# A change to a kernel

A Trainium2 kernel in raw Bass. Each change is traced through the code before it is run; then its result is given, and at the end why.

## The inputs

From the reference program:

~~~python
D_MODEL = 1024
BATCH = 1
SEQ = 1024
DEPTH = 2
GRID_W = 64
CTX_LEN = 256
N_MIXERS = 2
D_RNN = 1024
RG_HEADS = 8
RG_BLOCK = D_RNN // RG_HEADS
RG_CONV = 4
RG_C = 8.0
POOL_WINDOWS = (2, 4, 8, 16)
N_POOL_GROUPS = len(POOL_WINDOWS)
POOL_GROUP = D_MODEL // N_POOL_GROUPS
D_FF = 3 * D_MODEL
FFN_CONV = 3
N_MOD = 6
N_RG_LAYERS = (DEPTH + 1) // 2
N_POOL_LAYERS = DEPTH // 2
EPS = 1e-6
kernel_name = "hybrid_rglru_pool_dit_trunk"
_drawn_inputs = setup_inputs
def setup_inputs(seed: int = 0) -> dict:
    key = jax.random.key(seed)
    ks = iter(jax.random.split(key, 32))
    f32 = jnp.float32
    def nrm(shape, scale):
        return jax.random.normal(next(ks), shape, f32) * scale
    a0 = jax.random.uniform(next(ks), (N_RG_LAYERS, 2, D_RNN), f32, 0.9, 0.999)
    return {
        "x": nrm((BATCH, SEQ, D_MODEL), 1.0),
        "c": nrm((BATCH, D_MODEL), 1.0),
        "ctx": nrm((BATCH, CTX_LEN, D_MODEL), 1.0),
        "c_ctx": nrm((D_MODEL,), 1.0),
        "ada_w": nrm((DEPTH, D_MODEL, N_MOD * D_MODEL), 0.5 * D_MODEL ** -0.5),
        "ada_b": nrm((DEPTH, N_MOD * D_MODEL), 0.01),
        "norm_pre_mix": 1.0 + nrm((DEPTH, D_MODEL), 0.05),
        "norm_post_mix": 1.0 + nrm((DEPTH, D_MODEL), 0.05),
        "norm_pre_ffn": 1.0 + nrm((DEPTH, D_MODEL), 0.05),
        "norm_post_ffn": 1.0 + nrm((DEPTH, D_MODEL), 0.05),
        "rg_w_in": nrm((N_RG_LAYERS, D_MODEL, 2 * D_RNN), D_MODEL ** -0.5),
        "rg_conv_w": nrm((N_RG_LAYERS, RG_CONV, D_RNN), RG_CONV ** -0.5),
        "rg_conv_b": nrm((N_RG_LAYERS, D_RNN), 0.01),
        "rg_gate_a_w": nrm((N_RG_LAYERS, 2, RG_HEADS, RG_BLOCK, RG_BLOCK), RG_BLOCK ** -0.5),
        "rg_gate_a_b": nrm((N_RG_LAYERS, 2, D_RNN), 0.01),
        "rg_gate_x_w": nrm((N_RG_LAYERS, 2, RG_HEADS, RG_BLOCK, RG_BLOCK), RG_BLOCK ** -0.5),
        "rg_gate_x_b": nrm((N_RG_LAYERS, 2, D_RNN), 0.01),
        "rg_lambda": jnp.log(a0) - jnp.log1p(-a0),
        "rg_w_out": nrm((N_RG_LAYERS, D_RNN, D_MODEL), D_RNN ** -0.5),
        "pool_w": nrm((N_POOL_LAYERS, N_POOL_GROUPS, POOL_GROUP, POOL_GROUP), POOL_GROUP ** -0.5),
        "pool_b": nrm((N_POOL_LAYERS, D_MODEL), 0.01),
        "pool_scale": 1.0 + nrm((N_POOL_LAYERS, D_MODEL), 0.1),
        "ffn_w_up": nrm((DEPTH, D_MODEL, 2 * D_FF), D_MODEL ** -0.5),
        "ffn_conv_w": nrm((DEPTH, FFN_CONV, D_FF), FFN_CONV ** -0.5),
        "ffn_conv_b": nrm((DEPTH, D_FF), 0.01),
        "ffn_w_down": nrm((DEPTH, D_FF, D_MODEL), D_FF ** -0.5),
    }
def setup_inputs(seed=0):
    import zlib
    import numpy as np
    out = dict(_drawn_inputs(seed))
    spreads = {}
    factors = {'ctx': 4.244,
     'norm_post_mix': 2.679,
     'norm_post_ffn': 2.917,
     'rg_conv_b': 6.093,
     'rg_gate_a_b': 39.289,
     'rg_gate_x_b': 23.543,
     'pool_b': 8.0,
     'ffn_conv_b': 8.0}
    for name, (base, spread) in spreads.items():
        noise = np.random.default_rng([zlib.crc32(name.encode()), seed]).standard_normal(out[name].shape)
        drawn = base * np.exp(spread * noise) if base else spread * noise
        out[name] = __import__('jax').numpy.asarray(drawn.astype(out[name].dtype))
    for name, factor in factors.items():
        out[name] = (out[name] * factor).astype(out[name].dtype)
    return out
~~~

## The kernel

This version passes the check below. Parts that the changes do not touch are left out, as marked.

~~~python
from contextlib import ExitStack
import concourse.bass as bass
from concourse import mybir
P = 128
D = 1024
T = 1024
NC_ = 256
KT = D // P
HF = 512
NH = 8
FJ = 3 * D // P
GW = 64
# ... lines 13 to 38 left out
def build_trunk(nc, xT, ctxT, params, ada, wA, wB, wC, gatew, poolw, poolcnt, ident_in, outT):
    with ExitStack() as top:
# ... lines 41 to 55 left out
        rawC, S1, rawA = sb("rawC", [P, D]), sb("S1", [P, T]), sb("rawA", [P, D])
        Y = sb("Y", [P, KT, T])
# ... lines 58 to 60 left out
        S = [sb("S0", [P, T]), S1]
# ... lines 62 to 96 left out
        Ub, V, F_hi, t1, U2, So_hi, So_lo, E = overlay(
            112, ("Ub", [P, T + 2]), ("V", [P, T]), ("F_hi", [P, T], F32R), ("t1", [P, HF]), ("U2", [P, HF]),
            ("So_hi", [P, 3 * HF], F32R), ("So_lo", [P, 3 * HF], F32R), ("E", [P, KT, P]))
        So_raw, = overlay(134 + 1 / 128, ("So_raw", [P, 3 * HF]))
        acc1, = overlay(124 + 1 / 128, ("acc1", [P, T]))
        E_first, = overlay(128 + 1 / 128, ("E_first", [P, KT, P]))
# ... lines 103 to 110 left out
                 [T3_raw[:, k] for k in range(4)], [V[:, 0:HF], V[:, HF:T], acc1[:, 0:HF], acc1[:, HF:T]])
        OPS = {"11": (W_hi["A"], W_lo["A"], 0), "12": (W_hi["A"], W_lo["A"], HF),
               "S3": (W_hi["B"], W_lo["B"], 0), "22": (W_hi["B"], W_lo["B"], HF),
               "S1": (So_hi, So_lo, 0), "S2": (So_hi, So_lo, HF), "S4": (So_hi, So_lo, 2 * HF)}
        AGAINST = {"11": (H_hi[:, 0:4, 0:HF], H_lo[:, 0:4, 0:HF]), "12": (H_hi[:, 4:8, 0:HF], H_lo[:, 4:8, 0:HF]),
                   "S4": (H_hi[:, 4:8, HF:T], H_lo[:, 4:8, HF:T]), "22": (T_hi[3], T_lo[3]),
                   "S1": (T_hi[0], T_lo[0]), "S2": (T_hi[1], T_lo[1]), "S3": (T_hi[2], T_lo[2])}
        PE_ORDER = ("11", "12", "S4", "S1", "S2", "S3", "22")
        READY_ORDER = ("11", "12", "S1", "S2", "S4", "S3", "22")
        READY_FIRST = ("S4", "S1", "11", "12", "S2", "S3", "22")
        MADE_ORDER = ("S1", "S2", "S3", "S4")
        ADDED = ("u0", "u2", "u1_part", "u1", "u3", "v1", "v0")
        def step_at(L, j):
            return UP * L + (j - 1)
        def nth(order, name, t):
            return len(order) * t + (order.index(name) + 1 - len(order))
        def done_at(name, t):
            return nth(PE_ORDER, name, t)
        def ready_at(name, t, first=False):
            return nth(READY_FIRST if first else READY_ORDER, name, t)
        def unit_at(s, L, j=0):
            return N_STD + (2 * L + j if s == "A" else L)
        def raw_at(s, L, j=0):
            if isinstance(j, int) and j < 2:
# ... lines 135 to 141 stand in the diff
            return nth(ADDED, name, t)
        OUT = {"11": 2, "12": 3, "S4": 6, "S1": 7, "S2": 2, "S3": 3, "22": 2}
        ZT_hi, ZT_lo = overlay(("ZT_hi", [P, KT, T], F32R), ("ZT_lo", [P, KT, T], F32R))
        band, cnt1, edge = overlay(96, ("band", [P, BAND_AT[-1]], F32R), ("cnt1", [P, T]),
                                   ("edge", [P, len(WINDOWS), 2, GW]))
        pool_w, spare = overlay(128 + 1 / 128, ("pool_w", [P, 2, D]), ("spare", [P, 2 * D], F32R))
        cc, cnt_row = overlay(145 + 1 / 128, ("cc", [P, 3, len(WINDOWS) * KT]), ("cnt_row", [P, P]))
        cnt3, = overlay(120 + 1 / 128, ("cnt3", [P, T]))
        cnt = (raw["C"][:], cnt1[:], Ub[:, 0:T], cnt3[:])
        ps = top.enter_context(nc.psum_tensor("ps", [P, 8, 512], F32))
        AB01, AB23, AB45, AB67 = (ps[:, b:b + 2, :] for b in (0, 2, 4, 6))
        par_full, ctx_full, const_full = sem("par_full"), sem("ctx_full"), sem("const_full")
        x_full = [sem(f"x_full{q}") for q in range(4)]
        res_full = [sem(f"res_full{q}") for q in range(4)]
        ada_first_full = [sem(f"ada_first_full{q}") for q in range(4)]
        e_full, e1_full = sem("ada_full"), sem("ada_unit1_full")
        raw_full = {s: sem(f"raw_full_{s}") for s in "ABC"}
        w_hi = {s: sem(f"w_hi_{s}") for s in "ABC"}
        w_ready = {s: sem(f"w_ready_{s}") for s in "ABC"}
        made, op_hi, op_ready, op_done = sem("combined"), sem("op_hi"), sem("op_ready"), sem("op_done")
        t_raw, t_hi, t_lo, t4_lo = sem("t_raw"), sem("t_hi"), sem("t_lo"), sem("t4_lo")
        t1_made, up_added = sem("t1_made"), sem("up_added")
        x_saved = [sem(f"x_saved{q}") for q in range(2)]
        last_full, lastw_hi, lastw_ready = sem("last_w_full"), sem("last_w_hi"), sem("last_w_ready")
# ... lines 166 to 173 left out
        ada_out, ada_added, coef_ready = sem("ada_out"), sem("ada_added"), sem("coef_ready")
# ... lines 175 to 192 left out
        u_evac, tap_done, conv_a, conv_done = sem("u_evac"), sem("tap_done"), sem("conv_a"), sem("conv_done")
        gelu_done, f_mul, f_hi, f_ready = sem("gelu_done"), sem("f_mul"), sem("f_hi"), sem("f_ready")
        d_done, d_added, d_copied = sem("d_done"), sem("d_added"), sem("d_copied")
# ... lines 196 to 207 left out
        def flat(banks):
            return banks.rearrange("p a b -> p (a b)")
# ... lines 210 to 258 left out
        def _(sp_):
# ... lines 260 to 270 left out
            def load_unit(e):
                if isinstance(e, int) and e < 4:
                    sp_.wait_ge(red_made, 4 * NH + (0, 0, 2, 1)[e])
                else:
                    sp_.wait_ge(red_made, 4 * NH + e - 2)
                    if isinstance(e, int) and e == 4:
                        sp_.wait_ge(ada_out, NH + 3)
                dst, full = (E_first, e1_full) if isinstance(e, int) and e in (1, 3) else (E, e_full)
                sp_.dma_start(dst[:], ada[48 + e].rearrange("p (k m) -> p k m", k=KT)).then_inc(full, 16)
# ... lines 280 to 289 left out
            for q in range(4):
                load_x(q, Y, x_full)
# ... lines 292 to 300 left out
            sp_.wait_ge(ada_out, 1)
# ... lines 302 to 311 left out
            with sp_.Fori(1, NH - 1) as hd:
# ... lines 313 to 323 left out
            for n in range(NH + 2, N_STD + 1):
                load_raw("A", n)
                load_raw("B", n)
                if n == NH + 4:
# ... lines 328 to 330 left out
                    load_unit(1)
                    load_unit(0)
# ... lines 333 to 350 left out
            def load_up(L, j):
                n = N_STD - REPEATED + FJ * L + j
                first = isinstance(j, int) and j == 2
                if first:
                    sp_.wait_ge(w_ready["A"], unit_at("A", L, 1) + 1)
                else:
                    sp_.wait_ge(made, made_at("S4", step_at(L, j - 1)))
                    if isinstance(j, int) and j == 3:
                        sp_.wait_ge(op_ready, ready_at("12", step_at(L, 2), True))
                sp_.dma_start(raw["A"][:], wA[n]).then_inc(raw_full["A"], 16)
                if first:
                    sp_.wait_ge(w_ready["B"], unit_at("B", L) + 1)
                else:
                    sp_.wait_ge(op_ready, ready_at("22", step_at(L, j - 1)))
                sp_.dma_start(raw["B"][:], wB[n]).then_inc(raw_full["B"], 16)
            def load_down(L, j):
                sp_.wait_ge(d_done, 8 * (FJ * L + j))
                sp_.dma_start(raw["C"][:], wC[FJ * L + j]).then_inc(raw_full["C"], 16)
            def ffn_loads(L, j):
                load_down(L, j - 1)
                if L == 0:
                    load_unit(2 * j)
                    load_unit(2 * j + 1)
                if not (isinstance(j, int) and j > FJ - 3):
                    load_up(L, j + 2)
            def ffn(L):
                save_x(2 * L, 0)
                if L == 0:
                    load_unit(3)
                    load_unit(2)
                save_x(2 * L, 1)
# ... lines 382 to 389 stand in the diff
                sp_.dma_start(raw["B"][:], wC[FJ * L + FJ - 1]).then_inc(last_full, 16)
                ffn_loads(L, FJ - 1)
                reload_x(L)
            ffn(0)
            sp_.wait_ge(ada_out, NH + 1 + FJ)
            sp_.dma_start(pool_w[:], poolw.rearrange("u p c -> p u c")).then_inc(poolw_full, 16)
            sp_.wait_ge(conv_done, FJ)
            sp_.wait_ge(lastw_ready, 1)
            sp_.dma_start(raw["B"][:], wB[N_STD - REPEATED + FJ]).then_inc(raw_full["B"], 16)
            for g in (1, 2, 3, 0):
                if g == 3:
                    sp_.wait_ge(d_done, 8 * FJ)
                sp_.dma_start(cnt[g], poolcnt[g:g + 1, :].to_broadcast([P, T])).then_inc(cnt_full[g], 16)
            sp_.dma_start(raw["A"][:], wA[N_STD - REPEATED + FJ]).then_inc(raw_full["A"], 16)
            load_second(1)
            load_extra(1)
            ffn(1)
            for h in range(2):
                for m in range(KT):
                    wait_new(sp_, 3, h, m)
                    sp_.dma_start(outT[:, m, hs(h)], X[:, m, hs(h)]).then_inc(out_done, 16)
            sp_.wait_ge(out_done, 16 * 2 * KT)
        @block.tensor
        def _(pe):
# ... lines 414 to 422 left out
            def ada_direct(out):
                pe.wait_ge(e_full, 32)
                pe.wait_ge(e1_full, 32)
                for i, tile in enumerate((E, E_first)):
                    for k in range(KT):
                        mm = pe.matmul(out[:, i:i + 1], tile[:, k], silu_c[:, k, 0:1], start=k == 0, stop=k == KT - 1)
                mm.then_inc(ada_out, 1)
# ... lines 430 to 446 left out
            def ada_columns(n_red, n, out):
# ... lines 448 to 450 left out
                mm.then_inc(ada_out, 1)
# ... lines 452 to 508 left out
            mm.then_inc(ada_out, 1)
            norm(0, 0)
            norm(0, 1)
            def head(hd, last=False):
# ... lines 513 to 519 left out
                for gi in range(4):
                    if gi == 0:
                        pe.wait_ge(rec_evac, hd + 1)
                    elif gi == 1:
                        pe.wait_ge(ada_added, hd + 1)
# ... lines 525 to 540 left out
            pe.wait_ge(ada_added, 1)
# ... lines 542 to 544 left out
            with pe.Fori(1, NH - 1) as hd:
# ... lines 546 to 574 left out
                pe.wait_ge(y_evac, m + 1 if m < 4 else m + 5)
                for k in range(KT):
                    if m == 0:
                        wait_gated(1, k)
                    if (m, k) == (1, 1):
                        pe.wait_ge(y_evac, KT)
                        ada_columns(4 * NH, 4, ps[:, 7, 0:4])
                    if (m, k) == (1, 3):
                        square_sums(1, 0)
                    if (m, k) == (1, 7):
                        spread(1, 0)
                    if (m, k) == (5, 5):
                        square_sums(2, 0)
                    if (m, k) == (6, 1):
                        spread(2, 0)
                    mm = product(s, k * P, [(ps[:, m % 4], H_hi[:, k, hs(1)], H_lo[:, k, hs(1)])],
                                 k == 0, k == KT - 1)
                mm.then_inc(unit_done[s], 1)
            def down(L, j):
                c = FJ * L + j
                first = isinstance(j, int) and j == 0
                pe.wait_ge(w_ready["C"], DN * L + j + 1)
                pe.wait_ge(f_ready, DN * L + j + 1)
                for m in range(KT):
# ... lines 599 to 608 stand in the diff
                            pe.wait_ge(ada_added, NH + 2 + j)
                    elif m == 2:
                        pe.wait_ge(up_added, added_at("v1", step_at(L, j + 1)))
                    else:
                        pe.wait_ge(d_added, d_count(L, 8 * c + m - 2))
                    b = (0, 4, 2)[m % 3] if first else (4, 0, 6)[m % 3]
                    product("C", m * P, [(ps[:, b + h], F_hi[:, hs(h)], F_lo[:, hs(h)]) for h in range(2)])\
                        .then_inc(d_done, 1)
            def down_last(L):
                c = FJ * (L + 1) - 1
                q = 3 + 4 * L
                bank = (6, 7, 0, 1, 4, 5)
                def half_tile(n, last):
                    h, m = divmod(n, KT)
                    s, hi, lo = ("A", W_hi["B"], W_lo["B"]) if last else ("C", F_hi, F_lo_last)
                    return product(s, m * P, [(ps[:, bank[n % 6]], hi[:, hs(h)], lo[:, hs(h)])], not last, last)
                pe.wait_ge(w_ready["C"], DN * (L + 1))
                pe.wait_ge(f_ready, DN * (L + 1))
                pe.wait_ge(d_added, d_count(L, 8 * (c - 1)))
                pe.wait_ge(up_added, added_at("v1", UP * (L + 1)))
                for n in range(6):
                    if n == 2 and L == 0:
                        pe.wait_ge(ada_added, NH + FJ)
                    half_tile(n, False)
                pe.wait_ge(lastw_ready, L + 1)
                pe.wait_ge(last_ready, 2 * L + 1)
                for n in range(6):
                    half_tile(n, True).then_inc(d_done, 1)
                for n in range(6, 2 * KT):
                    if n == KT:
                        pe.wait_ge(last_ready, 2 * L + 2)
                    pe.wait_ge(d_added, d_count(L, 8 * (c - 1) + n - 5))
                    half_tile(n, False)
                    half_tile(n, True).then_inc(d_done, 1)
# ... lines 643 to 645 left out
                        square_sums(q, 0)
                    if n == 11:
                        spread(q, 0)
                square_sums(q, 1)
                spread(q, 1)
            def quarter(name, t, first=False):
                hi, lo, at = OPS[name]
                right = AGAINST[name]
                pe.wait_ge(op_ready, ready_at(name, t, first))
                for k in range(KT // 2):
                    if first and name == "22":
                        pe.wait_ge(t4_lo, 4 * (t // UP) + k + 1)
                    elif first and name in MADE_ORDER[:3]:
                        pe.wait_ge(t_lo, 12 * (t // UP) + 4 * MADE_ORDER.index(name) + k + 1)
                    for w, part in ((hi, 0), (hi, 1), (lo, 0)):
                        mm = pe.matmul(ps[:, OUT[name]], w[:, at + k * P:at + k * P + P], right[part][:, k],
                                       start=k == 0 and w is hi and part == 0,
                                       stop=k == KT // 2 - 1 and w is lo)
                mm.then_inc(op_done, 1)
            def ffn_step(L, j):
                t, c = step_at(L, j), FJ * L + j
                static = isinstance(j, int)
                first, last = static and j == 2, static and j == FJ - 1
# ... lines 669 to 682 stand in the diff
                quarter("S1", t, first)
                pe.wait_ge(t1_made, t)
                quarter("S2", t, first)
                pe.wait_ge(up_added, added_at("u0", t))
                quarter("S3", t, first)
                pe.wait_ge(up_added, added_at("u2", t))
                quarter("22", t, first)
                if not last:
                    down(L, j - 1)
            def first_pair(L, h):
                a, b, c = ("A", AB01), ("B", AB45), ("C", AB23)
                joint = 6 if h else 0 if L == 0 else KT
                order = [(u, k) for k in range(joint) for u in (a, b)]
                order += [(u, k) for u in (a, b) for k in range(joint, KT)]
                order += [(c, k) for k in range(KT)]
                for (s, banks), k in order:
                    if k == 0 and s == "C":
                        pe.wait_ge(extra_ready, L + 2)
                        if L == 0:
                            pe.wait_ge(y_evac, 2 * KT)
                    elif k == 0:
                        pe.wait_ge(w_ready[s], unit_at(s, L) + 1)
                    wait_h(pe, 2 + 2 * L, h, k)
                    if (L, h, s) == (0, 0, "A"):
                        if k == 0:
                            pe.wait_ge(y_evac, KT + 5)
                        if k == 3:
                            square_sums(1, 1)
                        if k == 7:
                            spread(1, 1)
                    mm = product(s, k * P, [piece(banks, H_hi, H_lo, k, h)], k == 0, k == KT - 1)
                    if h == 1 and k == KT - 1:
                        mm.then_inc(extra_done if s == "C" else unit_done[s], 1)
            def ffn(L):
                first_pair(L, 0)
                if L == 0:
                    pe.wait_ge(cols_full, 16)
# ... lines 720 to 734 stand in the diff
                    ffn_step(L, j)
                ffn_step(L, FJ - 1)
                down_last(L)
            ffn(0)
            norm(4, 0)
            def z_tile(i):
                b = 2 * (i % 3)
                if i == 0:
                    pe.wait_ge(poolw_full, 16)
                if i >= 3:
                    pe.wait_ge(zt_lo, i - 2)
                for g in range(4):
                    if i % 4 == 0:
                        pe.wait_ge(tile_affine, 2 * i + 2 * g + 2)
                    for k in range(2):
                        c = (g % 2) * 512 + k * 256
                        mm = pe.matmul(ps[:, b + g // 2, (g % 2) * 256:(g % 2) * 256 + 256],
                                       Y[:, 2 * g + k, i * P:i * P + P], pool_w[:, g // 2, c:c + 256],
                                       start=k == 0, stop=k == 1)
                mm.then_inc(z_done, 1)
            def window_sums(n):
                h, mt = n // KT, BOX_TILES[n]
                g, out = mt // 2, ps[:, n % 4]
# ... lines 758 to 801 left out
        def _(act):
# ... lines 803 to 808 left out
            def round_down(L, j):
                n = DN * L + j
                act.wait_ge(raw_full["C"], 16 * n + 16)
                if not (isinstance(n, int) and n == 0):
                    act.wait_ge(d_done, 8 * (FJ * L + j))
                A(W_hi["C"][:], raw["C"][:], ACT.Copy).then_inc(w_hi["C"], 1)
            def round_op(name, L, j):
                t = step_at(L, j)
                dst, _, at = OPS[name]
                if name in ("S1", "S2", "S4"):
                    act.wait_ge(made, made_at(name, t))
                    src, src_at = So_raw, at
                else:
                    s = "A" if name[0] == "1" else "B"
                    src, src_at = raw[s], at
                    act.wait_ge(raw_full[s], 16 * raw_at(s, L, j) + 16)
                    if name == "S3":
                        act.wait_ge(made, made_at("S3", t))
                    if isinstance(j, int) and j == 2:
                        act.wait_ge(unit_done[s], unit_at(s, L, 1) + 1)
                    else:
                        act.wait_ge(op_done, done_at(name, t - 1))
                A(dst[:, at:at + HF], src[:, src_at:src_at + HF], ACT.Copy).then_inc(op_hi, 1)
            def square(q, h, p, src, scale=1.0, bias=0.0):
# ... lines 833 to 835 left out
                elif q in (4, 6):
# ... lines 837 to 840 left out
                elif p < 2:
                    if q:
                        act.wait_ge(ssq_done[1], q)
                elif p >= 4:
# ... lines 845 to 850 left out
            def fill_h(i, L, ffn_part, h, ks=range(KT)):
                for k in ks:
                    act.wait_ge(x_scaled, 16 * i + 8 * h + k + 1)
                    c = 48 * L + 24 * ffn_part + k
                    if k % 2 == 0:
                        A(H_hi[:, k, hs(h)], Y[:, k, hs(h)], ACT.Identity, bias=M[:, c:c + 1]).then_inc(h_hi, 1)
                    else:
                        A(Y[:, k, hs(h)], Y[:, k, hs(h)], ACT.Identity, bias=M[:, c:c + 1]).then_inc(affine_made, 1)
                        act.wait_ge(affine_made, AFFINE_BASE[i] + 4 * h + k // 2 + 1)
                        A(H_hi[:, k, hs(h)], Y[:, k, hs(h)], ACT.Copy).then_inc(h_hi, 1)
# ... lines 861 to 872 left out
            for h in range(2):
                for m in range(KT):
                    act.wait_ge(x_full[m // 2], 16)
                    square(0, h, m, Y[:, m, hs(h)])
# ... lines 877 to 885 left out
            def gated_hi(h, k):
                act.wait_ge(gy_made, k + 1)
                A(H_hi[:, k, hs(h)], Y[:, k, hs(h)], ACT.Copy).then_inc(h_hi, 1)
            def head(hd, last=False):
# ... lines 890 to 894 left out
                A(rec[:, 2 + LAT:2 + TA], flat(ps[:, 1:3, :]), ACT.Copy).then_inc(rec_evac, 1)
# ... lines 896 to 901 left out
                for gi in range(4):
# ... lines 903 to 908 left out
                    A(dst[:, LAT:TA], flat(ps[:, b + 1:b + 3, :]), ACT.Sigmoid, bias=col(name, d * NH + hd))\
# ... lines 910 to 933 left out
                A(Y[:, hd], flat(AB67), ACT.Gelu_apprx_tanh).then_inc(g_made, 1)
# ... lines 935 to 942 left out
            with act.Fori(1, NH - 1) as hd:
# ... lines 944 to 965 left out
            for m in range(KT):
                act.wait_ge(out0_done, m + 1)
                square(1, 0, m, ps[:, m])
                A(Y[:, m, hs(0)], ps[:, m], ACT.Copy).then_inc(y_evac, 1)
# ... lines 970 to 975 left out
            def fill_ffn(L, h, ks=range(KT)):
                act.wait_ge(coef_ready, 2 + 2 * L)
                fill_h(1 + 2 * L, L, 1, h, ks)
            for m in range(KT):
# ... lines 980 to 988 left out
                if m < 5:
                    A(Y[:, m, hs(1)], ps[:, m % 4], ACT.Copy).then_inc(y_evac, 1)
                if m == KT - 1:
                    fill_ffn(0, 0, (6, 7))
                    round_hi(s, n + 1)
                    for e in (5, 6):
                        A(Y[:, e, hs(1)], ps[:, e % 4], ACT.Copy).then_inc(y_evac, 1)
# ... lines 996 to 1008 left out
            def round_t(L, n):
                for k in range(KT // 2):
                    act.wait_ge(t_raw, 16 * L + (0, 8, 4, 12)[n] + k + 1)
# ... lines 1012 to 1023 left out
                    act.wait_ge(up_added, added_at("u2", t - 1))
                A(t1[:], ps[:, OUT["11"]], ACT.Copy).then_inc(t1_made, 1)
            def copy_u(L, j, banks):
                if j:
                    act.wait_ge(extra_done, L + 1)
                else:
                    act.wait_ge(unit_done["A"], unit_at("A", L) + 1)
                if FJ * L + j:
                    act.wait_ge(conv_done, FJ * L + j)
                A(Ub[:, 1:T + 1], flat(banks), ACT.Copy).then_inc(u_evac, 1)
                act.wait_ge(u_evac, 2 * L + j + 1)
                if j:
                    act.wait_ge(f_mul, DN * L + j)
                tap(L, j)
            def round_f(L, j):
                act.wait_ge(f_mul, DN * L + j + 1)
                A(F_hi[:], S[1][:], ACT.Copy).then_inc(f_hi, 1)
            def ffn_first(L):
                round_second(L)
                copy_u(L, 0, AB01)
                round_t(L, 0)
                gelu(L, 0)
                round_t(L, 2)
                round_f(L, 0)
# ... lines 1048 to 1061 stand in the diff
                    round_op(name, L, 2)
            def copy_down(L, m):
                act.wait_ge(d_done, 8 * FJ * L + m + 1)
                A(Y[:, m], flat((AB01, AB45, AB23)[m % 3]), ACT.Copy).then_inc(d_copied, 1)
            def ffn_step(L, j):
                t = step_at(L, j)
                static = isinstance(j, int)
                last = static and j == FJ - 1
                round_f(L, j - 1)
                copy_p1(t)
                round_down(L, j - 1)
                if not last:
                    round_op("11", L, j + 1)
                    round_op("12", L, j + 1)
                    round_op("S1", L, j + 1)
                else:
                    act.wait_ge(last_full, 16 * L + 16)
                    act.wait_ge(op_done, done_at("12", t))
                    A(W_hi["A"][:], raw["B"][:], ACT.Copy).then_inc(lastw_hi, 1)
                act.wait_ge(up_added, added_at("u1", t))
                act.wait_ge(f_mul, DN * L + j)
                tap(L, j)
                if not last:
                    round_op("S2", L, j + 1)
                    round_op("S4", L, j + 1)
                    round_op("S3", L, j + 1)
                    round_op("22", L, j + 1)
# ... lines 1089 to 1096 left out
            def ffn(L):
# ... lines 1098 to 1100 left out
                with act.Fori(3, FJ - 1) as j:
                    ffn_step(L, j)
                ffn_step(L, FJ - 1)
                for n in range(2 * KT):
                    act.wait_ge(d_added, d_count(L, 8 * (FJ * (L + 1) - 2) + n + 1))
                    square(q, n // KT, n % KT, Y[:, n % KT, hs(n // KT)])
# ... lines 1107 to 1113 left out
            def affine(h):
                for k in range(KT):
                    act.wait_ge(x_scaled, 32 + 8 * h + k + 1)
                    A(Y[:, k, hs(h)], Y[:, k, hs(h)], ACT.Identity, bias=M[:, 48 + k:49 + k])\
                        .then_inc(tile_affine, 1)
            def z_hi(i):
                act.wait_ge(z_done, i + 1)
                A(ZT_hi[:, i], flat((AB01, AB23, AB45)[i % 3]), ACT.Copy).then_inc(zt_hi, 1)
# ... lines 1122 to 1137 left out
            act.wait_ge(d_done, 8 * FJ)
# ... lines 1139 to 1141 left out
            for n in range(2 * KT):
                h, mt = n // KT, BOX_TILES[n]
                act.wait_ge(pool_evac, n + 1)
                square(5, h, n % KT, Y[:, mt, hs(h)], col("pool_scale", mt), pbs[:, mt:mt + 1])
                A(Y[:, mt, hs(h)], Y[:, mt, hs(h)], ACT.Identity, scale=col("pool_scale", mt),
# ... lines 1147 to 1162 left out
        def _(pool):
# ... lines 1164 to 1170 left out
            def lo_of_odd(i, h, ks=range(1, KT, 2)):
                for k in ks:
                    pool.wait_ge(h_hi, H_BASE[FILL[i]] + 8 * h + k + 1)
                    TT(H_lo[:, k, hs(h)], Y[:, k, hs(h)], H_hi[:, k, hs(h)].bitcast(F32), ALU.subtract)\
# ... lines 1175 to 1192 left out
            def add_odd(i, h, ms):
                for m in ms:
# ... lines 1195 to 1199 left out
                    TT(X[:, m, hs(h)], X[:, m, hs(h)], Y[:, m, hs(h)], ALU.add).then_inc(x_new[1], 1)
            def combine(name, L, j):
# ... lines 1202 to 1204 left out
                dst, a, b, op, before = {
                    "S1": (S1_, B1, B2, ALU.add, None), "S2": (S2_, S1_, A1, ALU.subtract, "S1"),
                    "S3": (B1, A1, B1, ALU.subtract, "S1"), "S4": (S4_, A2, S2_, ALU.subtract, "S2")}[name]
# ... lines 1208 to 1238 left out
            def gated_lo(h, k):
                pool.wait_ge(h_hi, gated_at(h, k))
                TT(H_lo[:, k, hs(h)], Y[:, k, hs(h)], H_hi[:, k, hs(h)].bitcast(F32), ALU.subtract)\
# ... lines 1242 to 1258 left out
            with pool.Fori(1, NH - 1) as hd:
# ... lines 1260 to 1285 left out
            def lo_of_op(name, L, j):
                t = step_at(L, j)
                hi, lo, at = OPS[name]
                if name in ("S1", "S2", "S4"):
                    src = So_raw[:, at:at + HF]
                    if name != "S4":
                        pool.wait_ge(made, made_at("S2" if name == "S1" else "S4", t))
# ... lines 1293 to 1296 left out
            def ffn_first(L):
                lo_of_unit("A", unit_at("A", L, 1))
                combine("S1", L, 2)
# ... lines 1300 to 1303 left out
                combine("S4", L, 2)
# ... lines 1305 to 1337 left out
            def ffn(L):
                ffn_first(L)
                ffn_step(L, 2)
                with pool.Fori(3, FJ - 1) as j:
# ... lines 1342 to 1351 left out
            pool.wait_ge(ada_out, NH + 1 + FJ)
# ... lines 1353 to 1397 left out
        def _(dve):
# ... lines 1399 to 1433 left out
            def ada_sum(p, i):
                dve.wait_ge(ada_out, NH + 1 + p)
# ... lines 1436 to 1440 left out
            def ada_quad(hd):
# ... lines 1442 to 1444 left out
                for k in range(KT):
# ... lines 1446 to 1452 left out
                    else:
                        dve.wait_ge(ada_out, hd + 1)
                        STT(red[:], rows, s_k, total, ALU.mult, ALU.add).then_inc(red_made, 4)
            def add_ada_bias(out, first, n, count):
                dve.wait_ge(ada_out, count)
                TT(M[:, bass.ds(first, n)], out, col("ada_b", first, n), ALU.add).then_inc(ada_added, 1)
# ... lines 1459 to 1468 left out
            def scale_tiles(i, q, h, src, fill=True, ks=range(KT)):
                dve.wait_ge(rb_done[h], q + 1)
                for k in ks:
                    STT(Y[:, k, hs(h)], src[:, k, hs(h)], cA[:, i, k:k + 1], ps[:, rb_bank(q, h)],
                        ALU.mult, ALU.mult).then_inc(x_scaled, 1)
                    if fill and k % 2:
# ... lines 1475 to 1477 left out
                        STT(H_lo[:, e, hs(h)], Y[:, e, hs(h)], M[:, c:c + 1], H_hi[:, e, hs(h)].bitcast(F32),
                            ALU.add, ALU.subtract).then_inc(h_ready[0], 1)
            def gate_tiles(i, q, h, ms):
                dve.wait_ge(rb_done[h], q + 1)
                for m in ms:
                    STT(Y[:, m, hs(h)], Y[:, m, hs(h)], cG[:, i, m:m + 1], ps[:, rb_bank(q, h)],
                        ALU.mult, ALU.mult).then_inc(y_scaled, 1)
                    if m % 2:
# ... lines 1486 to 1490 left out
                        TT(X[:, m - 1, hs(h)], X[:, m - 1, hs(h)], Y[:, m - 1, hs(h)], ALU.add)\
# ... lines 1492 to 1550 left out
            dve.wait_ge(ada_out, 1)
            first = ps[:, 2, 0:2 * ADA0].rearrange("p (m v) -> p m v", v=2)
            TT(M[:, 0:ADA0], first[:, :, 0], col("ada_b", 0, ADA0), ALU.add)
            TT(Mc[:], first[:, :, 1], col("ada_b", 0, ADA0), ALU.add).then_inc(ada_added, 1)
            dve.wait_ge(ada_added, 1)
# ... lines 1556 to 1564 left out
            scale_tiles(0, 0, 0, Y)
            scale_tiles(0, 0, 1, Y)
# ... lines 1567 to 1591 left out
            def combine(hd):
# ... lines 1593 to 1596 left out
                TT(Y[:, hd], Y[:, hd], TH[0][:, LAT:TA], ALU.mult).then_inc(gy_made, 1)
            def gated_lo(h, k):
                dve.wait_ge(h_hi, gated_at(h, k))
                TT(H_lo[:, k, hs(h)], Y[:, k, hs(h)], H_hi[:, k, hs(h)].bitcast(F32), ALU.subtract)\
                    .then_inc(gated_dve, 1)
            def head(hd, last=False):
# ... lines 1603 to 1608 left out
                if last:
                    dve.wait_ge(ada_added, NH)
# ... lines 1611 to 1614 left out
                if not last:
                    convolve(hd + 1)
                    add_ada_bias(ps[:, 3, 0:4], ADA0 + 4 * hd, 4, hd + 2)
# ... lines 1618 to 1626 left out
            with dve.Fori(1, NH - 1) as hd:
# ... lines 1628 to 1630 left out
            add_ada_bias(ps[:, 7, 0:4], ADA0 + 4 * (NH - 1), 4, NH + 1)
            dve.wait_ge(ada_added, NH + 1)
            gates(1, 0, 1).then_inc(coef_ready, 1)
            norm_scale(1, 0)
            ada_sum(0, 1)
            dve.wait_ge(coef_ready, 2)
            gate_tiles(0, 1, 0, range(KT))
            chain_sums(2, 0, range(1, KT))
            chain_sums(1, 1, range(1, 4))
            norm_scale(2, 0)
            chain_sums(1, 1, (4,))
            scale_tiles(1, 2, 0, X, ks=range(6))
            chain_sums(1, 1, (5, 6))
            scale_tiles(1, 2, 0, X, ks=(6, 7))
            dve.wait_ge(sq_made[1], 16)
            dve.tensor_copy(Y[:, KT - 1, hs(1)], ps[:, 3]).then_inc(y_evac, 1)
            norm_scale(1, 1)
            ada_sum(0, 0)
            dve.wait_ge(y_evac, 2 * KT)
            gate_tiles(0, 1, 1, range(KT))
            chain_sums(2, 1, range(1, chain_end(2, 1)))
            norm_scale(2, 1)
            scale_tiles(1, 2, 1, X)
            def add_down(L, j):
                for m in range(KT):
# ... lines 1656 to 1664 stand in the diff
                coefs(2, 1, 0)
                coefs(3, 1, 1)
                shift_steps(1)
                gates(2, 1, 0)
                gates(3, 1, 1).then_inc(coef_ready, 1)
                dve.wait_ge(coef_ready, 4)
                dve.wait_ge(cols_step, 1)
                TS(cc[:, 2], cc[:, 1], ROUNDER, None, ALU.add).then_inc(cols_step, 1)
                dve.wait_ge(cols_step, 2)
                TS(cc[:, 0], cc[:, 2], -ROUNDER, -1.0, ALU.add, ALU.mult).then_inc(cols_ready, 1)
            def add_down_last(L):
                i, q = 1 + 2 * L, 3 + 4 * L
                for n in range(2 * KT):
                    h, m = divmod(n, KT)
                    dve.wait_ge(d_done, 8 * (FJ * (L + 1) - 2) + n + 1)
                    TT(Y[:, m, hs(h)], Y[:, m, hs(h)], ps[:, (6, 7, 0, 1, 4, 5)[n % 6]], ALU.add)\
                        .then_inc(d_added, 1)
                    if n == 3 and L == 0:
                        ada_sum(FJ - 1, 1)
                    if n == 9 and L == 0:
                        later_coefs()
                    if n in (3, 5, 7):
                        even_sum(q, 0, n - 1)
# ... lines 1688 to 1710 left out
            def right_raws(L):
# ... lines 1712 to 1716 left out
                for k in range(half):
                    minus(T_raw[0][k], Y[:, k, hs(1)], Y[:, k, hs(0)]).then_inc(t_raw, 1)
                dve.wait_ge(x_saved[1], 64 * (L + 1))
                for k in range(half):
                    if k == 2:
                        taps(L, 0)
                    if k % 2:
                        minus(T_raw[2][k], Y[:, k + half, hs(1)], Y[:, k, hs(1)]).then_inc(t_raw, 1)
                    else:
                        STT(T_raw[2][k], Y[:, k + half, hs(1)], dM[:, k:k + 1], Y[:, k, hs(1)],
                            ALU.add, ALU.subtract).then_inc(t_raw, 1)
                gated(L, 0)
                dve.wait_ge(x_saved[0], 64 * (L + 1))
                for k in range(half):
                    dve.wait_ge(t_raw, 16 * L + half + k + 1)
                    if k % 2:
                        TT(T_raw[1][k], T_raw[2][k], Y[:, k, hs(0)], ALU.add).then_inc(t_raw, 1)
                    else:
                        STT(T_raw[1][k], Y[:, k, hs(0)], M[:, a + k:a + k + 1], T_raw[2][k],
                            ALU.add, ALU.add).then_inc(t_raw, 1)
                for k in range(half):
                    dve.wait_ge(t_raw, 16 * L + 2 * half + k + 1)
                    if k % 2:
                        minus(T_raw[3][k], T_raw[1][k], Y[:, k + half, hs(0)]).then_inc(t_raw, 1)
                    else:
                        c = a + k + half
# ... lines 1743 to 1750 stand in the diff
            def conv_left(L, j):
                c = FJ * L + j
                dve.wait_ge(tap_done, c + 1)
                STT(S[0][:], Ub[:, 0:T], col("ffn_conv_w", 72 * L + j), S[0][:], ALU.mult, ALU.add)\
                    .then_inc(conv_a, 1)
            def conv_right(L, j):
                c = FJ * L + j
                dve.wait_ge(conv_a, c + 1)
                STT(S[0][:], Ub[:, 2:T + 2], col("ffn_conv_w", 72 * L + 48 + j), S[0][:], ALU.mult, ALU.add)\
                    .then_inc(conv_done, 1)
            def taps(L, j):
                conv_left(L, j)
                conv_right(L, j)
            def gated(L, j):
                dve.wait_ge(gelu_done, FJ * L + j + 1)
                if isinstance(j, int) and j < 2:
                    if j:
                        dve.wait_ge(unit_done["A"], unit_at("A", L, 1) + 1)
                        dve.wait_ge(d_done, 8 * (FJ * L + j))
                    else:
                        dve.wait_ge(unit_done["B"], unit_at("B", L) + 1)
                    TT(S[1][:], S[0][:], flat(AB67 if j else AB45), ALU.mult).then_inc(f_mul, 1)
                else:
                    dve.wait_ge(d_done, 8 * (FJ * L + j))
                    dve.wait_ge(up_added, added_at("v0", step_at(L, j)))
                    TT(S[1][:], S[0][:], V[:], ALU.mult).then_inc(f_mul, 1)
            def ffn_first(L):
                if L == 0:
                    dve.wait_ge(cols_made, 1)
# ... lines 1780 to 1796 stand in the diff
                first, last = static and j == 2, static and j == FJ - 1
                p = {name: ps[:, OUT[name]] for name in OPS}
                u_0, u_1 = Ub[:, 1:HF + 1], Ub[:, HF + 1:T + 1]
                if not first:
                    conv_right(L, j - 1)
                if L == 0 and not first:
                    ada_sum(j - 1, 1)
                gated(L, j - 1)
                dve.wait_ge(op_done, done_at("12", t))
                dve.wait_ge(t1_made, t)
                TT(u_0, t1[:], p["12"], ALU.add).then_inc(up_added, 1)
                if L == 0:
                    if not first:
                        add_ada_bias(ps[:, 0, 0:2], 46 + 2 * j, 2, NH + 1 + j)
                    ada_sum(j, 0)
                dve.wait_ge(op_done, done_at("S2", t))
                TT(U2[:], t1[:], p["S2"], ALU.add).then_inc(up_added, 1)
                dve.wait_ge(up_added, added_at("u2", t))
                dve.wait_ge(op_done, done_at("S1", t))
                TT(u_1, U2[:], p["S1"], ALU.add).then_inc(up_added, 1)
                dve.wait_ge(up_added, added_at("u1_part", t))
                dve.wait_ge(op_done, done_at("S4", t))
                TT(u_1, u_1, p["S4"], ALU.add).then_inc(up_added, 1)
                dve.wait_ge(op_done, done_at("S3", t))
                TT(U2[:], U2[:], p["S3"], ALU.add).then_inc(up_added, 1)
                dve.wait_ge(up_added, added_at("u3", t))
                TT(V[:, hs(1)], U2[:], p["S1"], ALU.add).then_inc(up_added, 1)
# ... lines 1824 to 1839 left out
            def ffn(L):
                ffn_first(L)
                ffn_step(L, 2)
                with dve.Fori(3, FJ - 1) as j:
# ... lines 1844 to 1847 left out
            def z_lo(i):
                dve.wait_ge(zt_hi, i + 1)
                TT(ZT_lo[:, i], flat((AB01, AB23, AB45)[i % 3]), ZT_hi[:, i].bitcast(F32), ALU.subtract)\
# ... lines 1851 to 1854 left out
            for n in range(2 * KT):
# ... lines 1856 to 1859 left out
                TT(Y[:, mt, hs(h)], ps[:, n % 4], cnt[mt // 2][:, hs(h)], ALU.mult).then_inc(pool_evac, 1)
# ... lines 1861 to 1929 left out
~~~

## The check

Each version is built for the chip and then run in the instruction-level simulator with its race detector on. The run must end, and the outputs must be finite and agree with the reference within bounds. A version can fail by a data race, a semaphore race, a deadlock, NaN or inf, wrong values, a read of memory that it has not written, or a refusal by the build. The simulator fills memory that was never written with NaN and refuses most reads of bytes that still belong to an earlier tile.

## Change 1, to the kernel above

~~~diff
--- before.py
+++ after.py
@@ -135,7 +135,7 @@
                 return N_STD + (FJ * L + j if s == "A" else (FJ - 1) * L)
             return N_STD + (FJ * L + j if s == "A" else (FJ - 1) * L + j - 1)
         def d_count(L, n):
-            return n - 4 * (L + 1)
+            return n - 8 * (L + 1)
         def made_at(name, t):
             return nth(MADE_ORDER, name, t)
         def added_at(name, t):
@@ -382,8 +382,14 @@
                 load_up(L, 2)
                 sp_.wait_ge(extra_done, L + 1)
                 sp_.dma_start(raw["C"][:], wC[FJ * L]).then_inc(raw_full["C"], 16)
+                load_down(L, 1)
+                if L == 0:
+                    load_unit(4)
                 load_up(L, 3)
-                with sp_.Fori(2, FJ - 2) as j:
+                if L == 0:
+                    load_unit(5)
+                load_up(L, 4)
+                with sp_.Fori(3, FJ - 2) as j:
                     ffn_loads(L, j)
                 ffn_loads(L, FJ - 2)
                 sp_.wait_ge(op_ready, ready_at("22", UP * (L + 1)))
@@ -599,10 +605,10 @@
                     if first:
                         if m == 2:
                             pe.wait_ge(u_evac, 2 * L + 2)
-                        if m > 2 and m % 2:
-                            pe.wait_ge(d_copied, 4 * L + m // 2)
-                        elif m > 2:
-                            pe.wait_ge(d_added, d_count(L - 1, 8 * c) + m // 2 - 1)
+                            if L == 0:
+                                pe.wait_ge(ada_added, NH + 3)
+                        if m > 2:
+                            pe.wait_ge(d_copied, 8 * L + m - 2)
                     elif m < 2:
                         pe.wait_ge(d_added, d_count(L, 8 * c))
                         if m == (not (isinstance(j, int) and j == 1)) and L == 0:
@@ -669,14 +675,15 @@
                 if not (first and L == 0):
                     pe.wait_ge(up_added, added_at("v0", t - 1))
                 if first:
-                    pe.wait_ge(d_copied, 4 * (L + 1))
-                    pe.wait_ge(d_added, d_count(L, 8 * (c - 1)) - 1)
+                    pe.wait_ge(d_copied, 8 * L + 6)
                 quarter("11", t, first)
                 quarter("12", t, first)
-                pe.wait_ge(d_added, d_count(L, 8 * (c - 1)))
                 if first:
+                    pe.wait_ge(d_copied, 8 * (L + 1))
                     pe.wait_ge(f_mul, DN * L + 2)
-                elif L == 0:
+                else:
+                    pe.wait_ge(d_added, d_count(L, 8 * (c - 1)))
+                if L == 0 and not first:
                     pe.wait_ge(ada_added, NH + j)
                     ada_columns(4 * NH + 2 * j - 2, 2, ps[:, 0, 0:2])
                 quarter("S4", t, first)
@@ -720,15 +727,17 @@
                     pe.matmul(ps[:, 6, 8:8 + 4 * KT], cnt_row[0:4 * KT], ident[0:4 * KT, 0:4 * KT],
                               start=True, stop=True).then_inc(cols_made, 1)
                     ada_columns(4 * NH + 2, 2, ps[:, 6, 0:2])
-                    ada_direct(ps[:, 6, 2:4])
                 norm(2 + 4 * L, 1)
                 first_pair(L, 1)
                 pe.wait_ge(w_ready["A"], unit_at("A", L, 1) + 1)
                 if L == 0:
-                    pe.wait_ge(ada_added, NH + 3)
+                    pe.wait_ge(ada_added, NH + 2)
                 for k in range(KT):
                     mm = product("A", k * P, [piece(AB67, H_hi, H_lo, k, h) for h in range(2)], k == 0, k == KT - 1)
                 mm.then_inc(unit_done["A"], 1)
+                if L == 0:
+                    pe.wait_ge(u_evac, 2)
+                    ada_direct(ps[:, 3, 0:2])
                 down(L, 0)
                 ffn_step(L, 2)
                 with pe.Fori(3, FJ - 1) as j:
@@ -1048,14 +1057,21 @@
                 round_down(L, 0)
                 copy_u(L, 1, AB23)
                 round_t(L, 1)
+                if L == 0:
+                    act.wait_ge(ada_out, NH + 3)
+                for name in ("S4", "S1"):
+                    round_op(name, L, 2)
+                act.wait_ge(t_raw, 16 * (L + 1))
                 copy_down(L, 0)
-                for name in ("S4", "S1", "11", "12"):
+                copy_down(L, 1)
+                for name in ("11", "12"):
                     round_op(name, L, 2)
-                copy_down(L, 2)
+                for m in range(2, 6):
+                    copy_down(L, m)
                 round_op("S2", L, 2)
-                copy_down(L, 4)
+                copy_down(L, 6)
                 gelu(L, 1)
-                copy_down(L, 6)
+                copy_down(L, 7)
                 act.wait_ge(unit_done["A"], unit_at("A", L, 1) + 1)
                 round_t(L, 3)
                 for name in ("S3", "22"):
@@ -1656,9 +1672,6 @@
                     dve.wait_ge(d_done, 8 * (FJ * L + j) + m + 1)
                     b = (4, 0, 6)[m % 3]
                     TT(Y[:, m], Y[:, m], flat(ps[:, b:b + 2, :]), ALU.add).then_inc(d_added, 1)
-            def copy_down(L, m):
-                dve.wait_ge(d_done, 8 * FJ * L + m + 1)
-                dve.tensor_copy(Y[:, m], flat((AB01, AB45, AB23)[m % 3])).then_inc(d_added, 1)
             def later_coefs():
                 add_ada_bias(ps[:, 3, 0:2], 46 + 2 * FJ, 2, NH + 1 + FJ)
                 dve.wait_ge(ada_added, NH + 1 + FJ)
@@ -1743,8 +1756,8 @@
                         STT(T_raw[3][k], T_raw[1][k], M[:, c:c + 1], Y[:, k + half, hs(0)],
                             ALU.subtract, ALU.subtract).then_inc(t_raw, 1)
                 dve.wait_ge(t_raw, 16 * L + 4 * half)
-            def right_lo(L, n, ks=range(KT // 2)):
-                for k in ks:
+            def right_lo(L, n):
+                for k in range(KT // 2):
                     dve.wait_ge(t_hi, 16 * L + (0, 8, 4, 12)[n] + k + 1)
                     TT(T_lo[n][:, k], T_raw[n][k], T_hi[n][:, k].bitcast(F32), ALU.subtract)\
                         .then_inc(t_lo, 1)
@@ -1780,17 +1793,13 @@
                     dve.wait_ge(ada_out, NH + 2)
                     dve.reciprocal(cc[:, 1], ps[:, 6, 8:8 + 4 * KT]).then_inc(cols_step, 1)
                     add_ada_bias(ps[:, 6, 0:2], 48, 2, NH + 2)
-                    add_ada_bias(ps[:, 6, 2:4], 50, 2, NH + 3)
                 right_raws(L)
+                if L == 0:
+                    add_ada_bias(ps[:, 3, 0:2], 50, 2, NH + 3)
                 right_lo(L, 0)
-                copy_down(L, 1)
                 taps(L, 1)
-                copy_down(L, 3)
-                right_lo(L, 1, (0, 1))
-                copy_down(L, 5)
-                right_lo(L, 1, (2, 3))
+                right_lo(L, 1)
                 right_lo(L, 2)
-                copy_down(L, 7)
             def ffn_step(L, j):
                 t = step_at(L, j)
                 static = isinstance(j, int)
~~~

### Trace

1. The hunks, in order.
- `d_count` subtracts 8 per layer instead of 4.
- SP: `load_down(L, 1)` and units 4 and 5 are peeled around `load_up(L, 3)` and `load_up(L, 4)`; the `Fori` starts at 3 (raw A/B/C, E, `e_full`).
- PE `down`, first: banks are now recycled on `d_copied` only, plus `ada_added` NH+3 at m=2.
- PE `ffn_step`, first: waits on `d_copied` 8L+6, then 8(L+1).
- PE `ffn`: `ada_direct` moves from bank 6 to bank 3, after the AB67 product.
- ACT: copies all eight tiles; S4/S1 move earlier behind `ada_out` NH+3; new wait on `t_raw` 16(L+1).
- DVE: `copy_down` is removed, `right_lo` is undivided, and the bias for columns 50-51 is read from bank 3 after `right_raws`.

2. Count of `d_added`. DVE no longer adds copy increments. Layer 0: downs 1..21 give 21*8=168, and `add_down_last` gives 16, total 184. At c=1, `d_count(0, 8)`=0; at c=2 it is 8, which is `add_down(0,1)`. At c=22 (`down_last`), 8*22-8=168, right. Layer 1, c=25: 200-16=184, exactly what layer 0 left; c=26 gives 192. The last wait in layer 0's square loop is 176+16-8=184. All match.

3. Bank reuse in `down(L, 0)`, b=(0,4,2)[m%3]. m=0 writes banks 0-1: `f_ready` follows `f_mul`, gelu and the tap, so `copy_u(L,0)` has read AB01. m=1 writes 4-5: the same `f_mul` is DVE's read of AB45. m=2 writes 2-3: `u_evac` 2L+2 covers ACT, and `ada_added` NH+3 covers DVE's read of bank 3. m=3 needs copy 0: `8 * L + 1`. m=7 needs copy 4: 8L+5. ACT copies in order 0..7, so every value names the right tile.

4. Step 2's quarters. 11 and 12 write banks 2 and 3, last held by tiles 2 and 5; `8 * L + 6` is copy 5. S4 and S1 write banks 6 and 7, which DVE reads in `gated(L,1)`; `f_mul` DN*L+2 closes that. `down(L,1)` writes 4-5 and 0-1, held by tiles 7 and 6; `8 * (L + 1)` was waited on before S4. From j=3 the `d_added` wait stands before S4 as before.

5. Is Y ordered for its new single writer? T_raw[3] reads Y[:, 4:8] last in `right_raws`. ACT waits `t_raw` 16(L+1) before copy 0, so every DVE read is over. Pool's `lo_of_odd` read odd Y tiles: `d_done` for tile 0 comes after `wait_h` in `first_pair`, hence after the low parts. The next writer is DVE's `add_down(L,1)`, which waits only on `d_done`. That `d_done` comes from PE after PE waited on `d_copied` 8(L+1), so the copies are complete through the chain.

6. `ada_direct` now reads E and E_first later. E_first lies just past 128 KiB for 4 KiB. The chain from 112: Ub 4104 bytes, V, F_hi, t1 and U2 put So_hi at that same start also, so E_first lies over the S1 and S2 parts. ACT's first write there is `round_op` of `"S1"`, now behind `act.wait_ge(ada_out, NH + 3)`. E starts just past 140 KiB, where So_lo and So_raw end. Unit 4 overwrites E only after `ada_out` NH+3. Could right-side raws placed in hidden lines overlie E_first? T_raw 0-2 are still read by `right_lo` while So_hi may already be filled, so they cannot share it; T_raw[3] is V and acc1, ending where E_first starts.

7. Bank 3 at the moved write: PE waits `u_evac` 2, ACT's completed read of AB23. Two column groups are opened one after the other, so the second start clears bits but no unfinished sum. In bank 6 the remaining DVE reads are the reciprocal and the bias for 48; the AB67 product waits `ada_added` NH+2, the later of the two on DVE. Increments on DVE stay ordered: 48 gives NH+2, 50 gives NH+3, and step 3 adds NH+4 at column 52. `right_raws` in layer 0 has no printed use of columns 50-51.

8. Deadlock around `ada_out` NH+3. PE needs `e_full` 32 and `e1_full` 32, loaded by units 3 and 2 ahead of these SP entries. It needs `u_evac` 2: ACT's `copy_u(0,1)` wants `conv_done` 1 and `f_mul` 1, both inside DVE's `right_raws`, before the bias wait. It needs the second A unit, which ACT handles in `round_second` at the start. No cycle. ACT's `t_raw` wait asks DVE only for `right_raws`, whose printed waits are gelu 0, saves and its own counts. `made` for S4 comes from Pool and load_up(2); Pool's lines in between are partly left out, so this link rests on the unchanged stream.

9. Does ACT's copy order stall PE? m=3 needs copy 0, whose `d_done` is already possible. `round_op` 11/12 need only raws and unit completions. Copies 2..5 need m up to 5, which needs copy 3 at most. gelu 1 stands before copy 7 and needs `taps(L,1)`: DVE reaches it after the bias and `right_lo(L,0)`. Nothing circular.

10. SP order. `load_down(L,1)` wants `d_done` 8(FJ*L+1), i.e. `down(L,0)`, which needs nothing from load_up(3). Unit 4 wants `red_made` 4NH+2 and `ada_out` NH+3. Unit 5 wants `red_made` 4NH+3, made by `ada_sum(2,0)` in step 2 from unit 4. load_up(4) wants step 3's S4 and 22, fed by load_up(3). The loop's first trip 3 loads down 2, units 6 and 7, up 5; the last, 21, loads up 23. Nothing is skipped or doubled.

11. Waits lost with DVE's `copy_down`: `d_done` values of 2, 4, 6 and 8 stood before parts of `right_lo`. Might T_lo[1] or T_lo[2] overlie something that only those waits freed? `right_lo` still waits `t_hi`, and ACT already made T_hi[1] and T_hi[2] without any `d_done` of `down(L, 0)`. The T_lo placement is left out; in layer 1 no `ada_out` wait replaces those waits. The t_lo increments keep the order 0, 1, 2, matching 4*index+k+1.

12. Weighing. Counts, banks, Y handover, E_first and queue orders all close on printed lines. The riskiest new access is ACT's S1 write over E_first, closed by `act.wait_ge(ada_out, NH + 3)`; the residual risk is the unseen T_lo placement. The forecast is a pass.

Verdict before the run: it passes the check (chance of passing: 80 in 100).

### Result

The version passed the check. It also gave the right result on a Trainium2 chip.

## Why change 1 passed

A near version failed with a data race:

~~~text
RaceCondition: Single-core race (core 0)
WRITE(So_hi) without proper synchronization with prior op READ(E_first) which is PE instruction #1833, but this WRITE is only synchronized with PE instructions through #1776.
Prior Instruction I-1820 :  PE Matmult out=[dt.float32@ps_set+1537:[[4096, 128], [1, 1]]] in=[dt.float32@silu_c_set:[[16, 128], [1, 1]], dt.float32@E_first_set:[[1024, 128], [1, 128]]] start_tensor_calc=True stop_tensor_calc=False tile_size=(128, 128) tile_position=(0, 0) 
[cut]
~~~

From that version to this one:

~~~diff
--- before.py
+++ after.py
@@ -1058,6 +1058,9 @@
                 copy_u(L, 1, AB23)
                 round_t(L, 1)
+                if L == 0:
+                    act.wait_ge(ada_out, NH + 3)
                 for name in ("S4", "S1"):
                     round_op(name, L, 2)
+                act.wait_ge(t_raw, 16 * (L + 1))
                 copy_down(L, 0)
                 copy_down(L, 1)
~~~

The easiest place to break was the storage shared by `E_first` and `So_hi`. Both start at the same byte, just past 128 KiB, and `E_first`'s 4096 bytes cover the S1 and S2 parts of `So_hi`. The change moves `ada_direct` behind the AB67 product and moves ACT's S4/S1 rounding ahead of `copy_down(L, 0)`. For S1 the printed `round_op` waits only on `made`, which says nothing about PE's reads of `E_first`.

The near version lacked `act.wait_ge(ada_out, NH + 3)`. Its message names WRITE(So_hi) against PE's READ(E_first) #1833, synchronized only through #1776. The printed matmul writes at `ps_set+1537`, which is 3*512+1: bank 3, column 1, the `E_first` column of `ada_direct(ps[:, 3, 0:2])`. The writer is likely S1, since S4 starts past those 4096 bytes. `mm.then_inc(ada_out, 1)` sits on `ada_direct`'s last matmul, so the added wait orders ACT behind all these reads. The message supplies the rule: an overlapping write must be synchronized with the earlier read.

Before the change, `ada_direct` preceded `first_pair(L, 1)`, whose `extra_done` ACT awaited in `copy_u`.

The other added wait, `t_raw` 16(L+1), keeps ACT's copies into `Y` behind the T_raw[3] reads of tiles 4 to 7; `round_t(L, 1)` had shown only 16L+12. Its removal alone is not run.

The trace in hindsight. The forecast was right. Step 6 decided it: it found the shared bytes and the closing wait.

Step 2's "At c=22 (`down_last`)" is false: `c` is 23 there and c-1 is 22; the value 168 stands. Step 8's list of `right_raws`' printed waits is incomplete: `taps(L, 0)` also waits on `tap_done`, and `gated(L, 0)` on `unit_done["B"]`. Step 9's "m up to 5, which needs copy 3 at most" is loose: m=5 waits for 8L+3, which is copies 0 to 2. Step 11's "2, 4, 6 and 8 stood before parts of `right_lo`" is false: only 2, 4 and 6 did, since `copy_down(L, 7)` came after it.

Step 6's claim that T_raw 0-2 "cannot share" was a guess. That placement, step 11's T_lo placement and step 8's Pool link rested on left-out lines. The run found no fault in them, and the chip's result was right.

To carry over. When a matmul that reads a buffer is moved later, or a write to bytes overlaid on that buffer is moved earlier, check that the writer is ordered behind the last of those reads, for instance by a wait on a semaphore raised by it or by a later matmul.
